# A change to a kernel

A Trainium2 kernel in Tile. Each change is traced through the code before it is run; then its result is given, and at the end why.

## The inputs

From the reference program:

~~~python
D_MODEL = 1024
BATCH = 1
SEQ = 512
DEPTH = 2
N_EVEN = (DEPTH + 1) // 2
N_ODD = DEPTH // 2
D_PLE = 256
EPS = 1e-6
CONV_GROUPS = 8
CONV_GROUP_DIM = 64
CONV_DIM = CONV_GROUPS * CONV_GROUP_DIM
CONV_WIDTH = 3
GMLP_HEADS = 8
GMLP_HEAD_DIM = 64
GMLP_DIM = GMLP_HEADS * GMLP_HEAD_DIM
GMLP_CHUNK = 128
EVEN_IN = 3 * CONV_DIM + 2 * GMLP_DIM
EVEN_MIX = CONV_DIM + GMLP_DIM
MLA_HEADS = 8
MLA_NOPE = 64
MLA_ROPE = 32
MLA_V = 64
MLA_QK = MLA_NOPE + MLA_ROPE
Q_LORA = 384
KV_LORA = 256
ROPE_THETA = 10000.0
ATTN_BLOCK = 128
MLSTM_HEADS = 4
MLSTM_QK = 64
MLSTM_V = 128
MLSTM_CHUNK = 64
ODD_IN = Q_LORA + KV_LORA + MLA_ROPE + 2 * MLSTM_HEADS * MLSTM_QK + 2 * MLSTM_HEADS * MLSTM_V + 2 * MLSTM_HEADS
ODD_MIX = MLA_HEADS * MLA_V + MLSTM_HEADS * MLSTM_V
D_FF = -(-8 * D_MODEL // (3 * 256)) * 256
DEPTH_2 = 1
GLA_HEADS = 4
GLA_DK_HEAD = 64
GLA_DV_HEAD = 128
GLA_DK = GLA_HEADS * GLA_DK_HEAD
GLA_DV = GLA_HEADS * GLA_DV_HEAD
GLA_GATE_RANK = 16
GLA_GATE_TAU = 16.0
def setup_inputs(seed=0):
    out = dict(first_inputs(seed))
    for name, value in second_inputs(seed + 1).items():
        if name != "x":
            out[name + "_2"] = value
    return out
def setup_inputs(seed=0):
    import zlib
    import numpy as np
    out = dict(_drawn_inputs(seed))
    spreads = {}
    factors = {'g_ple': 3.712,
     'ev_g_v': 3.423,
     'od_g_qa': 8.0,
     'od_g_kva': 7.628,
     'od_g_q': 8.0,
     'od_g_k': 8.0,
     'od_g_mh': 17.177,
     'gla_b_gate_2': 4.566,
     'gla_norm_2': 29.222,
     'swa_sinks_2': 64.0,
     'ffn_conv_b_2': 24.192,
     'norm_mix_pre_2': 3.241,
     'norm_mix_post_2': 6.798,
     'norm_ffn_pre_2': 4.791,
     'norm_ffn_post_2': 7.002,
     'gla_w_gate_up_2': 2.787,
     'pool_scale_2': 8.0,
     'w_branch_swa_2': 3.461}
    for name, (base, spread) in spreads.items():
        noise = np.random.default_rng([zlib.crc32(name.encode()), seed]).standard_normal(out[name].shape)
        drawn = base * np.exp(spread * noise) if base else spread * noise
        out[name] = __import__('jax').numpy.asarray(drawn.astype(out[name].dtype))
    for name, factor in factors.items():
        out[name] = (out[name] * factor).astype(out[name].dtype)
    return out
~~~

## The kernel

This version passes the check below. Parts that the changes do not touch are left out, as marked.

~~~python
import math
from contextlib import ExitStack
import numpy as np
import concourse.bass as bass
import concourse.tile as tile
from concourse import mybir
F32 = mybir.dt.float32
F32R = mybir.dt.float32r
BF16 = mybir.dt.bfloat16
I32 = mybir.dt.int32
AF = mybir.ActivationFunctionType
ALU = mybir.AluOpType
AX = mybir.AxisListType
P = 128
T = 512
NT = T // P
D = 1024
KD = D // P
FF = 2816
KF = FF // P
EPS = 1e-6
NEG = -1e30
def two_pi_parts():
    rest, parts = 2 * math.pi, []
    for _ in range(3):
# ... lines 26 to 31 left out
        self.parts, self.at, self.n = [], {}, 0
    def add(self, name, a):
        a = np.asarray(a)
        if a.shape[0] < P:
            a = np.concatenate([a, np.zeros((P - a.shape[0], a.shape[1]), a.dtype)])
        self.at[name] = (self.n, a.shape[1])
        self.parts.append(a)
        self.n += a.shape[1]
    def array(self):
        return np.ascontiguousarray(np.concatenate(self.parts, axis=1))
def constants():
    i = np.arange(P)
    f = np.float32
    tiles = {n: Cols() for n in ("base", "c0", "c1", "c2", "lev")}
# ... lines 46 to 74 left out
def prepare(a):
# ... lines 76 to 94 left out
    ql, kvl, kpe, mq, mk, mv, mo, mi, mf = np.split(w, np.cumsum([384, 256, 32, 256, 256, 512, 512, 4]).tolist(), axis=1)
    misc = np.zeros((D, P), w.dtype)
# ... lines 97 to 105 left out
    gq, gk, gv, gl, gr, sq, sk, sv, pu, gates = np.split(
# ... lines 107 to 109 left out
    sq = sq.reshape(D, 2, 4, 64).transpose(0, 2, 1, 3).reshape(D, 512)
# ... lines 111 to 125 left out
    c.add("w_conv", np.concatenate([col(a["ev_w_conv"][0][i]) for i in range(3)], axis=1))
# ... lines 127 to 133 left out
    rows = []
    for n in ("q", "k"):
        g = a[f"od_g_{n}"][0]
        c.add(f"g_{n}n", np.concatenate([g[:64], np.ones(32, g.dtype)])[:, None])
        rows += [g[64:], g[80:], g[64:80]]
    o["rope_g"] = np.ascontiguousarray(np.broadcast_to(np.concatenate(rows)[None], (P, 128)))
# ... lines 140 to 145 left out
    c.add("sink", np.broadcast_to(a["swa_sinks_2"][0][None], (P, 8)))
    for i in range(3):
        c.add(f"fconv{i}", col(a["ffn_conv_w_2"][0][i]))
    c.add("fconvb", col(a["ffn_conv_b_2"][0]))
    o["cols"] = c.array()
    where = {}
    for n, tl in constants().items():
        o[f"const_{n}"] = tl.array()
        where.update({m: (n, *v) for m, v in tl.at.items()})
    return o, c.at, where
FP32_COL = 1.67e-3
# ... lines 157 to 164 stand in the diff
class Flow:
    def __init__(self, banks, limits):
        self.t = 0.0
        self.events = {}
        self.ready = {}
        self.engine = {"v": 0.0, "s": 0.0, "g": 0.0, "d": 0.0}
        self.frees = []
        self.last = {}
        self.banks = banks
        self.wbufs = 6
        self.limits = limits
# ... lines 176 to 179 left out
    def add(self, gen, rank=None, cls=None):
        self.count += 1
        if rank is None:
            self.rank += 1
            rank = self.rank
        s = Stream(rank, self.count, gen, cls)
        i = len(self.pend)
        while i and (self.pend[i - 1].rank, self.pend[i - 1].seq) > (rank, self.count):
            i -= 1
        self.pend.insert(i, s)
    def op(self, eng, cost, outs, ins):
        start = max([self.engine[eng], self.t] + [self.ready.get(a, 0.0) for a in ins])
        end = start + cost
        self.engine[eng] = end
        for a in outs:
            self.ready[a] = end + 0.2
        for a in ins:
            self.last[a] = end
        return end
    def when(self, *aps):
        return max([self.t] + [self.ready.get(name_of(a), 0.0) for a in aps])
    def set(self, key, *aps):
        self.events[key] = self.when(*aps)
    def free_read(self, ps):
        self.frees.append((max(self.t, self.last[name_of(ps)]), 1))
    def free(self, n, *aps):
        self.frees.append((self.when(*aps), n))
    def ready_at(self, s):
        if not s.started and s.cls and self.running[s.cls] >= self.limits[s.cls]:
            return None
        if s.need is None:
            return s.at
        kind, arg = s.need
        at = s.at
        if kind == "wait":
            for k in arg:
                if k not in self.events:
                    return None
                at = max(at, self.events[k])
            return at
        if kind == "ready":
            return max([at] + [self.ready.get(a, 0.0) for a in arg])
        if kind == "wbuf":
            return at if self.wbufs else None
        free = self.banks
        if free >= arg:
            return at
        for w, n in sorted(self.frees):
            free += n
            if free >= arg:
                return max(at, w)
        return None
    def run(self):
        while self.pend:
# ... lines 234 to 236 left out
            for s in self.pend:
                r = self.ready_at(s)
                if r is None:
                    continue
# ... lines 241 to 281 left out
        self.rank, self.seq, self.gen, self.cls = rank, seq, gen, cls
        self.started, self.at, self.need = False, 0.0, None
# ... lines 284 to 290 left out
class Engine:
    READS = ("in_", "in0", "in1", "data", "data0", "data1", "mask", "scalar", "scalar1", "bias", "scale")
    def __init__(self, flow, key, eng, cost):
        self.flow, self.key, self.eng, self.cost = flow, key, eng, cost
    def __getattr__(self, op):
        def call(*a, **k):
# ... lines 297 to 301 left out
            if op == "dma_start":
                end = self.flow.op(self.key, c, [], [name_of(v) for v in ins])
# ... lines 304 to 326 left out
class Chunks(list):
    def __init__(self, flow, n):
        super().__init__([None] * n)
        self.flow = flow
        flow.count += 1
        self.id = flow.count
    def put(self, i, parts):
        self[i] = parts
        self.flow.set((self.id, i), *parts)
# ... lines 336 to 342 left out
HALVES = (slice(0, T // 2), slice(T // 2, T))
class Kernel:
# ... lines 345 to 349 left out
        self.tp = pool("tp", 61)
        self.sp = pool("sp", 40)
        self.wr = pool("wr", 3)
        self.wh = pool("wh", 6)
        self.wl = pool("wl", 6)
        self.ps = pool("ps", 8, space=bass.MemoryType.PSUM)
        self.cols_at, self.const_at = cols_at, const_at
        self.flow = Flow(8, {"unit": 4, "mla": 3, "mlstm": 2, "swa": 2, "gla": 2, "head": 3})
        self.V = Engine(self.flow, "v", nc.vector, vector_cost)
        self.S = Engine(self.flow, "s", nc.scalar, scalar_cost)
        self.G = Engine(self.flow, "g", nc.gpsimd, gpsimd_cost)
        self.add = self.flow.add
    def t(self, name, dt=F32, n=T):
        return self.tp.tile([P, n], dt, name=name, tag="t")
    def bank(self, name):
        return self.ps.tile([P, T], F32, name=name, tag="ps")
    def small(self, name, n=16):
        return self.sp.tile([P, 16], F32, name=name, tag="small")[:, :n]
    def c(self, name, i=0, n=1, rows=slice(0, P)):
        a, _ = self.cols_at[name]
        return self.cols[rows, a + i:a + i + n]
# ... lines 371 to 378 left out
        (eng or self.G).dma_start(out=t[:, :n], in_=src)
        self.const_tiles[name] = t
        return t
    def mul(self, out, a, b, op=ALU.mult):
        self.V.tensor_tensor(out=out, in0=a, in1=b, op=op)
    def stt(self, out, a, scalar, b, op0=ALU.mult, op1=ALU.mult):
        self.V.scalar_tensor_tensor(out=out, in0=a, scalar=scalar, in1=b, op0=op0, op1=op1)
    def ts(self, out, a, s1, s2=None, op0=ALU.mult, op1=None):
        k = {} if op1 is None else {"op1": op1}
        self.V.tensor_scalar(out=out, in0=a, scalar1=s1, scalar2=s2, op0=op0, **k)
    def act(self, out, x, f, **k):
        if self.pinned is not None and f in (AF.Exp, AF.Ln):
            with self.tc.issue_after(self.pinned):
                return self.S.activation(out=out, in_=x, func=f, **k)
        return self.S.activation(out=out, in_=x, func=f, **k)
    def pin(self, after=None):
# ... lines 395 to 401 left out
    def mm(self, out, a, b, start=True, stop=True):
        self.nc.tensor.matmul(out, a, b, start=start, stop=stop)
    def tr(self, out, x):
        self.nc.tensor.transpose(out, x, self.k("ident"))
    def raw_weights(self, src, n, name, parts=1):
        raw = self.wr.tile([P, 1024], F32, name=f"{name}_raw", tag="raw")
# ... lines 408 to 411 left out
    def weights(self, src, n=1024, name="w"):
        nc = self.nc
        raw, parts = self.early.pop(0) if self.early else self.raw_weights(src, n, name)
        hi = self.wh.tile([P, 1024], F32R, name=f"{name}_hi", tag="hi")
        lo = self.wl.tile([P, 1024], F32R, name=f"{name}_lo", tag="lo")
# ... lines 417 to 423 left out
    def split(self, src, name, put=None, scale=None, free=0):
        hi, lo = self.t(f"{name}_hi", F32R), self.t(f"{name}_lo", F32R)
        self.act(hi, src, AF.Copy, **({} if scale is None else {"scale": scale}))
        yield ("ready", hi)
        if scale is None:
            self.mul(lo, src, hi.bitcast(F32), ALU.subtract)
        else:
            self.stt(lo, src, scale, hi.bitcast(F32), ALU.mult, ALU.subtract)
        if free:
            self.flow.free(free, lo)
        put((hi, lo))
    def mm3(self, out, a, b, start, stop):
        mm = self.nc.tensor.matmul
        mm(out, a[0], b[0], start=start, stop=False)
        mm(out, a[0], b[1], start=False, stop=False)
        mm(out, a[1], b[0], start=False, stop=stop)
    def unit(self, src, xs, name, evac, waits=(), order=None):
        flow = self.flow
        order = list(order or range(len(xs)))
        ps = w = None
        for n, i in enumerate(order):
# ... lines 445 to 449 left out
            if n % 8 == 0:
                flow.wbufs += n > 0
                yield ("wbuf",)
                lo = 8 * (n // 8)
# ... lines 454 to 461 left out
        flow.ready[name_of(ps)] = flow.t
# ... lines 463 to 468 left out
        flow = self.flow
# ... lines 470 to 511 left out
    def tm_units(self, src, xs, name, evac, waits=()):
        shared = {}
        left = [2, 2]
        def one(half, pair):
            ps = None
            for j in range(2):
                t = 2 * pair + j
                ts = slice(t * P, (t + 1) * P)
                for kc in range(len(xs)):
# ... lines 521 to 527 left out
                    if (half, kc // 4) not in shared:
                        lo = kc // 4 * 4
# ... lines 530 to 547 left out
    def row_units(self, src, xs, cols, name, evac, waits=()):
        flow = self.flow
        whole = 2 * cols > 1024 or len(xs) * cols > 1024
        ws = {}
        left = [2 * NT if whole else NT] * 2
        def one(t, half):
            ts = slice(t * P, (t + 1) * P)
            ps = None
            for kc in range(len(xs)):
# ... lines 557 to 566 left out
                at = (half if whole else kc) * cols
# ... lines 568 to 579 left out
    def row_product(self, src, xs, name, evac, after):
        flow = self.flow
        n, last = len(xs), 6
        banks = {}
        every = [(t, half) for t in range(NT) for half in range(2)]
        def product(b, kc, w):
            t, half = b
            if b not in banks:
                yield ("bank",)
                banks[b] = self.bank(f"{name}{t}{half}")
            yield ("wait", xs.key(kc))
            self.mm3(banks[b], [v[:, t * P:(t + 1) * P] for v in xs[kc]], [v[:, half * T:(half + 1) * T] for v in w], kc == 0, kc == n - 1)
            yield ("pe", TRIPLE)
# ... lines 593 to 613 left out
        ws = {}
# ... lines 615 to 630 left out
        self.G.tensor_tensor(out=rc, in0=v, in1=self.mhalf[:, :n], op=ALU.pow)
# ... lines 632 to 679 left out
        def __init__(self, kern, gain, name, pool=False):
            super().__init__(kern, name, KD, D, pool)
            self.gain, self.xs, self.parts = gain, Chunks(kern.flow, KD), [None] * KD
        def put(self, i, x):
            kern = self.kern
            yield ("ready", x)
            yield from kern.split(x, f"{self.name}_xg{i}", lambda p: self.xs.put(i, p), kern.c(self.gain, i))
            sq = self.square(x)
            yield ("ready", sq)
            self.sum(sq)
# ... lines 690 to 721 left out
        for _ in range(WARM):
# ... lines 723 to 732 left out
    def out_proj(self, src, ys, gain, name, order=None):
# ... lines 734 to 742 left out
    def even_mixer(self, norm):
        d, flow = self.d, self.flow
        xs, r = norm.xs, norm.key("r")
        ys = Chunks(flow, 8)
        env = {}
        def consts():
            yield ("wait", xs.key(7))
            self.load_consts("c0", eng=self.nc.sync)
            ws = [self.t(f"w0s{i}") for i in range(2)]
# ... lines 752 to 765 left out
        done = [0] * NT
# ... lines 767 to 823 left out
        def mix(j):
            yield ("wait", "ws", *[("vh", t) for t in range(NT)])
            yield ("bank",)
            mx = self.bank(f"mix{j}")
# ... lines 828 to 853 left out
    def ffn(self, norm, l):
        d, flow = self.d, self.flow
        xs, r = norm.xs, norm.key("r")
        self.add(norm.finish())
        hs = Chunks(flow, KF)
        env = {}
# ... lines 860 to 885 left out
    def ple(self, norm, l):
        d, flow = self.d, self.flow
        xs, r = norm.xs, norm.key("r")
        nxt = self.Norm(self, "g_mix1" if l == 0 else "mix_pre", f"n3_{l}")
        pt = Chunks(flow, 2)
# ... lines 891 to 899 left out
        def proj(n0):
            w = None
            for n in range(n0, n0 + 4):
                yield ("wait", pt.key(0), pt.key(1))
# ... lines 904 to 940 left out
        self.G.dma_start(out=pi[:, :NT], in_=self.d["pos"])
        self.G.dma_start(out=g[:, :P], in_=self.d["rope_g"])
        yield ("ready", pi, g)
        pf = self.small("posf", NT)
        self.V.tensor_copy(out=pf, in_=pi[:, :NT])
# ... lines 946 to 979 left out
    def latent(self, n_tiles, gain, n, name, norm):
        flow = self.flow
# ... lines 982 to 989 left out
        def rest(ps, i):
            hi, lo, sq = self.t(f"{name}_hi{i}", F32R), self.t(f"{name}_lo{i}", F32R), self.t(f"{name}_sq{i}")
# ... lines 992 to 1019 left out
    def odd_mixer(self, norm):
        nc, d, flow = self.nc, self.d, self.flow
        xs, rk = norm.xs, norm.key("r")
        env = {}
        ys = Chunks(flow, 8)
        top = self.add
        def tables():
            yield ("wait", ("pp", 0, 2))
            cs = [self.load_consts(n) for n in ("c1", "c2")]
            yield ("ready", *cs)
            yield from self.rope_tables(env)
            idb = self.idb = self.cp.tile([P, P], BF16, name="ident_b")
            self.V.tensor_copy(out=idb, in_=self.k("ident"))
            neg = env["neg"] = self.t("neg_b", BF16)
# ... lines 1034 to 1044 left out
        def evac_misc(ps):
            misc = env["misc"] = self.t("misc")
# ... lines 1047 to 1087 left out
        mv = [None] * NT
        def evac_mv(t, half, ps):
            if mv[t] is None:
                v = self.t(f"mv{t}", n=520)
                mv[t] = v.rearrange("p (h d) -> p h d", d=130)
                self.V.memset(mv[t][:, :, 128:130], 1.0)
            self.act(mv[t][:, 2 * half:2 * half + 2, 0:128], ps.rearrange("p (h d) -> p h d", d=128), AF.Copy, scale=norm.rc[:, t:t + 1])
            flow.set(("mv", t, half), mv[t])
        def evac_mo(h):
            def f(ps):
                y = env["so", h] = self.t(f"so{h}")
                self.mul(y, ps, norm.r)
                flow.set(("mo", h), y)
            return f
        def sigmoids():
            yield ("wait", *[("mo", h) for h in range(4)])
# ... lines 1104 to 1106 left out
        Q, K, av = [None] * 8, [None] * 8, [None] * NT
        rows = {}
        evac_kv, fin_kv, kvl, ktot = self.latent(2, "g_kva", 256, "kvl", norm)
        evac_q, fin_q, ql, qtot = self.latent(3, "g_qa", 384, "ql", norm)
        heads3 = lambda a, n: a[:, :4 * n].rearrange("p (h d) -> p h d", d=n)
        per_head = lambda a, n: a.rearrange("p (h o) -> p h o", o=1).to_broadcast([P, 4, n])
        def head_rstd(ss, tot, t, ns, name, pool):
            m = 4 * len(ns)
            v, y = self.small(f"{name}_v", m), self.small(f"{name}_rc", m)
            for i, n in enumerate(ns):
                self.ts(v[:, 4 * i:4 * i + 4], ss[:, 4 * i:4 * i + 4], tot[n][:, t:t + 1], EPS, ALU.mult, ALU.add)
            if pool:
                self.G.tensor_tensor(out=y, in0=v, in1=self.mhalf[:, :m], op=ALU.pow)
            else:
                yield ("ready", v)
                self.act(y, v, AF.Ln)
                self.act(y, y, AF.Exp, scale=-0.5)
                yield ("ready", y)
                y2 = self.small(f"{name}_y2", m)
                self.mul(y2, y, y)
                self.stt(v, v, -0.5, y2)
                self.stt(y, v, 1.5, y, ALU.add, ALU.mult)
            yield ("ready", y)
# ... lines 1130 to 1142 stand in the diff
            yield ("ready", ss)
# ... lines 1144 to 1151 stand in the diff
            self.act(sq[:, :384], ps[:, :384], AF.Square)
            yield ("ready", sq)
            ss = self.small(f"qss{t}{half}", 8)
            s3 = heads3(sq, 96)
            self.V.tensor_reduce(out=ss[:, 0:4], in_=s3[:, :, 0:64], op=ALU.add, axis=AX.X)
            self.V.tensor_reduce(out=ss[:, 4:8], in_=s3[:, :, 64:96], op=ALU.add, axis=AX.X)
            yield ("ready", ss)
            rc = yield from head_rstd(ss, qtot, t, (64, 32), f"q{t}{half}", Q_POOL)
            qt = rows["q", t, half] = self.t(f"qt{t}{half}")
            q3 = heads3(qt, 96)
            self.stt(heads3(sq, 32), p3[:, :, 64:96], qtot["s"][:, t:t + 1], per_head(rc[:, 4:8], 32))
            self.stt(q3[:, :, 0:64], p3[:, :, 0:64], qtot["s"][:, t:t + 1], per_head(rc[:, 0:4], 64))
            flow.free_read(ps)
            yield ("wait", "tables")
            yield ("ready", sq)
            cos, sin = (v[:, t:t + 1].to_broadcast([P, 4, 32]) for v in env["qt"])
            self.rope(self.G, q3[:, :, 64:96], heads3(sq, 32), cos, sin, heads3(sq[:, P:], 32))
            flow.set(("q", t, half), qt)
        def k_rope():
            yield ("wait", "misc", "tables")
            misc = env.pop("misc")
            yield ("bank",)
            ps = self.bank("kpe")
            for t in range(NT):
                self.nc.tensor.transpose(ps[:, t * 32:(t + 1) * 32], misc[0:32, t * P:(t + 1) * P], self.k("ident", 0, 32, rows=32))
# ... lines 1177 to 1181 left out
            ss = self.small("kpe_ss", NT)
            self.V.tensor_reduce(out=ss, in_=sq, op=ALU.add, axis=AX.X)
            rc = self.rsqrt(ss, NT, 1.0 / 32, "kpe")
            yield ("ready", rc)
            self.mul(x, ps[:, :P].rearrange("p (t j) -> p t j", j=32), rc.rearrange("p (t o) -> p t o", o=1).to_broadcast([P, NT, 32]))
            flow.free_read(ps)
            self.rope(self.V, y, x, *env["kt"], b)
            yield ("ready", k)
            for half in range(2):
                for t in range(NT):
                    yield ("wait", ("kn", t, half))
                    kt = rows["k", t, half]
                    self.act(heads3(kt, 96)[:, :, 64:96], y[:, t:t + 1].to_broadcast([P, 4, 32]), AF.Copy)
                    flow.set(("k", t, half), kt)
        def turn(n, h, heads, gain):
            half = h // 4
            yield ("wait", *[(n, t, half) for t in range(NT)])
            yield ("bank",)
            ps = self.bank(f"{n}T{h}")
# ... lines 1201 to 1264 stand in the diff
            q, k = env["mqk", h // 2], env["mqk", 2 + h // 2]
            yield ("bank",)
            mr = self.bank(f"M{h}")
            for t in range(NT):
                self.tr(mr[:, t * P:(t + 1) * P], env["mcol"][:, 4 * t + h:4 * t + h + 1].to_broadcast([P, P]))
            yield ("pe", 0.44)
            sw = []
            for s in range(NT):
                n = T - s * P
                w = self.t(f"W{h}_{s}")
                self.act(w[:, :n], mr[:, s * P:], AF.Exp, scale=-1.0, bias=env["gcol"][:, 4 * s + h:4 * s + h + 1])
                if s == NT - 1:
                    flow.free(1, w)
                self.G.affine_select(out=w[:, :P], in_=w[:, :P], pattern=[[1, P]], compare_op=ALU.is_ge, fill=0.0, base=0, channel_multiplier=-1)
                sw.append(w)
            for s in range(NT):
                n = T - s * P
                yield ("ready", sw[s])
                yield ("bank",)
                ps = self.bank(f"S{h}_{s}")
                self.mm(ps[:, :n], k[a, s * P:(s + 1) * P], q[a, s * P:])
                yield ("pe", n * FP32_COL)
                self.stt(sw[s][:, :n], ps[:, :n], 0.125, sw[s][:, :n])
                flow.free(1, sw[s])
            den, dm, ss = self.small(f"den{h}", 4), self.small(f"dm{h}", 4), self.small(f"mss{h}", 4)
# ... lines 1290 to 1293 left out
            yield ("wait", *[("mv", t, h // 2) for t in range(NT)])
            for u in range(2):
                yield ("bank",)
                nb = self.bank(f"num{h}_{u}")[:, 0:260].rearrange("p (t d) -> p t d", d=130)
                for i in range(2):
                    t = 2 * u + i
                    for s in range(t + 1):
                        self.mm(nb[:, i, 0:129], sw[s][:, (t - s) * P:(t - s + 1) * P], mv[s][:, h, 0:129], s == 0, s == t)
# ... lines 1302 to 1304 left out
                banks.append(nb)
# ... lines 1306 to 1312 left out
            rs = self.rsqrt(ss, 4, 1.0 / 128, f"mh{h}")
# ... lines 1314 to 1324 left out
            tr = self.bank(f"mtr{h}")
# ... lines 1326 to 1344 left out
        k_units = self.row_units(d["w1_kv"], kvl, T, "kv", evac_k, (("tot", "kvl"),))
        q_units = self.row_units(d["w1_q"], ql, 384, "q", evac_qh, (("tot", "ql"),))
# ... lines 1347 to 1362 left out
    def second_mixer(self, norm):
        d, flow = self.d, self.flow
        xs, rk = norm.xs, norm.key("r")
        env = {}
        add = self.add
# ... lines 1368 to 1378 left out
        def scaled(name, scale=None):
# ... lines 1380 to 1398 left out
        def decay(j):
            yield ("wait", ("z2", "low"), "c2")
# ... lines 1401 to 1415 left out
            for t in range(NT):
                ts = slice(t * P, (t + 1) * P)
# ... lines 1418 to 1420 left out
        ya, yb, yc = Chunks(flow, 4), Chunks(flow, 4), Chunks(flow, 4)
# ... lines 1422 to 1425 left out
        def silus():
            yield ("wait", *[("z2", f"gr{c}") for c in range(4)], *[("attn", h) for h in range(4)], *[("wo", q) for q in range(NT)])
# ... lines 1428 to 1431 left out
        def sigmoid(i):
            yield ("wait", ("z2", f"gate{i}"), *[("sr", c) for c in range(4)])
# ... lines 1434 to 1470 left out
        flow = self.flow
# ... lines 1472 to 1489 left out
    def post(self, src, ys, after):
        flow = self.flow
# ... lines 1492 to 1494 left out
        def rows(t, half):
# ... lines 1496 to 1545 left out
    def last(self, src, ys, after):
        flow = self.flow
        xt, ys_g, env = self.x_rows, {}, {}
# ... lines 1549 to 1565 left out
    def gla(self, env, gv, ys):
        flow = self.flow
        levels = (64, 32, 16, 8, 4, 2, 1)
        blocks = lambda a, L: a.rearrange("p (n l) -> p n l", l=2 * L)
        tiles = lambda a: a.rearrange("p (t l) -> p t l", l=P)
        attn = [None] * 4
        qh, st = [None] * 2, [None] * 2
        def states(j):
            yield ("wait", ("b", j), ("z2", f"gk{j}"), ("z2", f"gq{j}"))
            b, gk, gq = env["b", j], env[f"gk{j}"], env[f"gq{j}"]
            b3 = tiles(b)
            e, k, last = self.t(f"eb{j}"), self.t(f"kd{j}"), self.small(f"el{j}", 4)
# ... lines 1578 to 1588 left out
            tr = self.bank(f"ktr{j}")
# ... lines 1590 to 1611 left out
        def level(j):
            yield ("wait", ("b", j), ("z2", f"gk{j}"), ("z2", f"gq{j}"), "lev")
            b, gk, gq = env["b", j], env[f"gk{j}"], env[f"gq{j}"]
            for i in range(2):
                a = attn[2 * j + i] = self.t(f"attn{2 * j + i}")
                self.G.memset(a, 0.0)
                rows = slice(64 * i, 64 * i + 64)
                yield ("bank",)
                ps = self.bank(f"diag{j}{i}")
                for t in range(NT):
                    ts = slice(t * P, (t + 1) * P)
# ... lines 1623 to 1626 left out
            heads = [slice(0, 64), slice(64, 128)]
# ... lines 1628 to 1630 left out
            for li, L in enumerate(levels):
# ... lines 1632 to 1648 left out
                for t in range(NT):
                    ts = slice(t * P, (t + 1) * P)
                    self.mm(ps[:, ts], zt[:, ts], zq[:, ts])
                yield ("pe", 0.86)
                for i in range(2):
                    m4 = self.k(f"m{L}").bitcast(I32).rearrange("p (o n l) -> p o n l", o=1, l=L).to_broadcast([P, NT, nt, L])
                    self.V.copy_predicated(halves(attn[2 * j + i]), m4, by_head(ps)[:, :, i])
                flow.free(1, attn[2 * j], attn[2 * j + 1])
            for i in range(2):
                flow.set(("attn", 2 * j + i), attn[2 * j + i])
        def out(h):
            j, rows = h // 2, slice(64 * (h % 2), 64 * (h % 2) + 64)
# ... lines 1661 to 1663 left out
            for t in range(NT):
                ts = slice(t * P, (t + 1) * P)
                self.mm(o[:, ts], attn[h][:, ts], gv[t][:, h * P:(h + 1) * P], True, t == 0)
                if t:
                    self.mm(o[:, ts], qh[j][rows, ts], st[j][rows, (t - 1) * P:t * P], False, True)
            yield ("pe", 1.55)
            on, oc = self.t(f"gon{h}"), self.t(f"goc{h}")
            self.act(on, o, AF.Square)
            yield ("ready", on)
            ss = self.small(f"gss{h}", 4)
            self.V.tensor_reduce(out=ss, in_=tiles(on), op=ALU.add, axis=AX.X)
            rs = self.rsqrt(ss, 4, 1.0 / 128, f"gn{h}")
            yield ("ready", rs)
            self.mul(tiles(on), tiles(o), rs.rearrange("p (t o) -> p t o", o=1).to_broadcast([P, NT, P]))
            flow.free(1, on)
# ... lines 1679 to 1681 left out
            tr = self.bank(f"gtr{h}")
            for t in range(NT):
                self.tr(tr[:, t * P:(t + 1) * P], on[:, t * P:(t + 1) * P])
            yield ("pe", 0.88)
            sr = env[f"gr{h}"]
            self.stt(sr, tr, self.c("gla_norm", h), sr)
            flow.free(1, sr)
            yield ("ready", sr)
            yield from self.split(sr, f"yga{h}", lambda p: ys.put(h, p))
        for j in range(2):
            self.add(states(j))
        for j in range(2):
            self.add(level(j))
        for h in range(4):
# ... lines 1696 to 1702 stand in the diff
            self.V.tensor_copy(out=neg[:, 0:P], in_=self.k("neg_prev"))
            self.V.tensor_copy(out=neg[:, P:2 * P], in_=self.k("neg_qk"))
            nsink = env["nsink"] = self.small("nsink", 8)
            self.ts(nsink, self.c("sink", 0, 8), -1.0)
            yield ("bank",)
            tr = self.bank("svtr")
# ... lines 1709 to 1719 stand in the diff
            k0 = 0 if qb else P
# ... lines 1721 to 1795 stand in the diff
        flow = self.flow
        yield ("wait", ("z2", f"pu{g}"), "lev")
        win = (2, 4, 8, 16)[g]
        u = s = env[f"pu{g}"]
        step = 1
        while step < win:
            s2 = self.t(f"pool{g}_{step}")
            self.V.tensor_copy(out=s2[:, 0:step], in_=s[:, 0:step])
            self.mul(s2[:, step:], s[:, step:], s[:, :T - step], ALU.add)
            s = s2
            step *= 2
            yield ("ready", s)
        self.mul(s[:, 0:16], s[:, 0:16], self.k("invcnt", 16 * g, 16))
        self.mul(s[:, 0:16], s[:, 0:16], u[:, 0:16], ALU.subtract)
        self.stt(s[:, 16:], s[:, 16:], 1.0 / win, u[:, 16:], ALU.mult, ALU.subtract)
        yield ("ready", s)
        yield ("bank",)
        ps = self.bank(f"poolo{g}")
        self.mm(ps, env["pw"][:, g * P:(g + 1) * P], s)
        yield ("pe", 0.86)
        yield from self.split(ps, f"yp{g}", lambda p: ys.put(g, p), self.c("pool_scale", g), free=1)
    def conv_ffn(self, norm):
        d, flow = self.d, self.flow
        xs, r = norm.xs, norm.key("r")
        self.add(norm.finish())
        hs = Chunks(flow, KF)
        env = {}
        def evac(i):
            def f(ps):
                u = self.t(f"cu{i}", n=T + 2)
                self.G.memset(u[:, 0:2], 0.0)
# ... lines 1827 to 1829 left out
        def conv(i, u):
            yield ("ready", u)
            a = self.t(f"cv{i}")
            self.act(a, u[:, 0:T], AF.Identity, scale=self.c("fconv0", i), bias=self.c("fconvb", i))
            yield ("ready", a)
            for k in (1, 2):
                self.stt(a, u[:, k:k + T], self.c(f"fconv{k}", i), a, ALU.mult, ALU.add)
# ... lines 1837 to 1868 left out
~~~

## The check

Each version is built for the chip and then run in the instruction-level simulator with its race detector on. The run must end, and the outputs must be finite and agree with the reference within bounds. A version can fail by a data race, a semaphore race, a deadlock, NaN or inf, wrong values, a read of memory that it has not written, or a refusal by the build. The simulator fills memory that was never written with NaN and refuses most reads of bytes that still belong to an earlier tile. Tile gives a tile its slot at its first write; tiles of one tag take their slots in the order in which the code first writes them, while other ready work may be reordered; a deadlock over slots is found when the kernel is built. The race detector takes semaphore waits and drains, with what follows from them, as order. Queue order serves between TensorE's matmuls and transposes, except in the row-tile case below; on another engine it does not order a compute instruction's write after an earlier compute instruction's read, whatever the distance. It also counts as data races, when nothing orders them, two engines on one PSUM bank and 32-partition quadrant, reads included; two matmuls from different row tiles of one tiling mode into one bank and quadrant; and two Pool instructions in which different Q7 cores both read or both write the same 16 partitions, the cores being counted from each operand's start partition. A wait on an engine's compute instruction covers its earlier compute instructions. Most reads of SBUF or PSUM bytes last written under another tensor's name are refused, padding included.

## Change 1, to the kernel above

~~~diff
--- before.py
+++ after.py
@@ -157,8 +157,8 @@
 TRIPLE = 0.648
 LEVEL_POOL = ()
 ODD_ORDER = """fin_kv fin_q gates k_rope turn:0 turn:1 mla:0 mla:1 mla:2 mla:3 mla:4 mla:5 mla:6 mla:7
-mlstm:0 mlstm:1 mlstm:2 mlstm:3 sigmoids kvl:0 kvl:1 ql:0 misc ql:1 ql:2 k_units:0 q_units:0 k_units:1 q_units:1
-mqk:0 mqk:2 mqk:1 mqk:3 mv mo:0 mo:1 mo:2 mo:3"""
+mlstm:0 mlstm:1 mlstm:2 mlstm:3 sigmoids kvl:0 kvl:1 ql:0 misc ql:1 ql:2 k_units:0 q_units:0 mqk:0 k_units:1 q_units:1
+mqk:2 mqk:1 mqk:3 mv mo:0 mo:1 mo:2 mo:3"""
 K_POOL, Q_POOL, TURN_DVE = True, False, 3
 WARM = 16
 START = [("c", 0), ("x", 0), ("w", 0), ("x", 1), ("x", 2), ("w", 1), ("x", 3), ("x", 4), ("w", 2), ("x", 5), ("x", 6), ("x", 7)]
@@ -1130,13 +1130,13 @@
             return y
         def evac_k(t, half, ps):
             if av[t] is None:
-                av[t] = self.t(f"av{t}")
+                av[t] = self.t(f"av{t}_hi", F32R), self.t(f"av{t}_lo", F32R)
             p3 = ps.rearrange("p (h d) -> p h d", d=P)
             sq = self.t(f"ksq{t}{half}")
             s3 = heads3(sq, 64)
             self.act(s3, p3[:, :, 0:64], AF.Square)
-            self.act(av[t][:, half * 256:(half + 1) * 256].rearrange("p (h d) -> p h d", d=64), p3[:, :, 64:P], AF.Copy, scale=ktot["s"][:, t:t + 1])
-            flow.set(("av", t, half), av[t])
+            hi, lo = (w[:, half * 256:(half + 1) * 256].rearrange("p (h d) -> p h d", d=64) for w in av[t])
+            self.act(hi, p3[:, :, 64:P], AF.Copy, scale=ktot["s"][:, t:t + 1])
             yield ("ready", sq)
             ss = self.small(f"kss{t}{half}", 4)
             self.V.tensor_reduce(out=ss, in_=s3, op=ALU.add, axis=AX.X)
@@ -1144,8 +1144,10 @@
             rc = yield from head_rstd(ss, ktot, t, (64,), f"k{t}{half}", K_POOL)
             kt = rows["k", t, half] = self.t(f"kt{t}{half}")
             self.stt(heads3(kt, 96)[:, :, 0:64], p3[:, :, 0:64], ktot["s"][:, t:t + 1], per_head(rc, 64))
+            flow.set(("kn", t, half), kt)
+            self.stt(lo, p3[:, :, 64:P], ktot["s"][:, t:t + 1], hi.bitcast(F32), ALU.mult, ALU.subtract)
             flow.free_read(ps)
-            flow.set(("kn", t, half), kt)
+            flow.set(("av", t, half), *av[t])
         def evac_qh(t, half, ps):
             p3 = heads3(ps, 96)
             sq = self.t(f"qsq{t}{half}")
@@ -1201,64 +1203,90 @@
             for t in range(NT):
                 self.tr(ps[0:96, t * P:(t + 1) * P], heads3(rows[n, t, half], 96)[:, h % 4])
             yield ("pe", 0.44)
-            y = heads[h] = self.t(f"{n}h{h}")
-            if h % 4 == TURN_DVE:
-                self.ts(y[0:96, :], ps[0:96, :], gain()[0:96, :])
-            else:
-                self.act(y[0:96, :], ps[0:96, :], AF.Copy, scale=gain()[0:96, :])
-            flow.free_read(ps)
-            flow.set((f"{n}h", h), y)
-        oc = [None] * 4
+            g = gain()[0:96, :]
+            hi, lo = self.t(f"{n}h{h}_hi", F32R)[0:96], self.t(f"{n}h{h}_lo", F32R)[0:96]
+            self.act(hi, ps[0:96, :], AF.Copy, scale=g)
+            yield ("ready", hi)
+            self.stt(lo, ps[0:96, :], g, hi.bitcast(F32), ALU.mult, ALU.subtract)
+            flow.free(1, lo)
+            heads[h] = hi, lo
+            flow.set((f"{n}h", h), lo)
+        obs = [None] * 4
+        rr = [None] * 4
         def mla(h):
             c, i = h // 2, h % 2
             yield ("wait", ("qh", h), ("kh", h))
+            if rr[c] is None:
+                rr[c] = self.small(f"rr{c}", 2 * NT)
+            rs, mx = self.small(f"rs{h}", NT), self.small(f"mx{h}", NT)
+            tiles = [self.t(f"p{h}_{k}") for k in range(3)]
+            p = {3: tiles[0], 2: tiles[1][:, 0:384], 0: tiles[1][:, 384:512], 1: tiles[2][:, 0:256]}
             for qb in reversed(range(NT)):
                 n = (qb + 1) * P
                 qs = slice(qb * P, n)
                 yield ("bank",)
                 s = self.bank(f"s{h}_{qb}")
-                self.mm(s[:, :n], Q[h][0:96, qs], K[h][0:96, :n], True, False)
+                self.mm3(s[:, :n], [w[:, qs] for w in Q[h]], [w[:, :n] for w in K[h]], True, False)
                 self.mm(s[:, qs], self.idb, env["neg"][:, :P], False, True)
-                yield ("pe", n * FP32_COL + 0.06)
-                mx, rs, rr = self.small(f"mx{h}_{qb}", 1), self.small(f"rs{h}_{qb}", 1), self.small(f"rr{h}_{qb}", 1)
-                self.V.tensor_reduce(out=mx, in_=s[:, :n], op=ALU.max, axis=AX.X, negate=True)
+                yield ("pe", 3 * max(n * 0.417e-3, 0.107) + 0.06)
+                self.V.tensor_reduce(out=mx[:, qb:qb + 1], in_=s[:, :n], op=ALU.max, axis=AX.X, negate=True)
                 yield ("ready", mx)
-                p = self.t(f"p{h}_{qb}")
-                self.act(p[:, :n], s[:, :n], AF.Exp, bias=mx, accum_out=rs)
-                flow.free(1, p)
-                yield ("ready", p)
-                self.V.reciprocal(out=rr, in_=rs)
+                self.act(p[qb], s[:, :n], AF.Exp, bias=mx[:, qb:qb + 1], accum_out=rs[:, qb:qb + 1])
+                flow.free(1, p[qb])
+            self.V.reciprocal(out=rr[c].rearrange("p (t i) -> p t i", i=2)[:, :, i], in_=rs)
+            yield ("ready", *tiles)
+            yield ("wait", *[("av", t, h // 4) for t in range(NT)])
+            ob = None
+            done = []
+            for kbs in ((0,), (1,), (2, 3)):
                 yield ("bank",)
-                pb = self.bank(f"pb{h}_{qb}")
-                for kb in range(qb + 1):
-                    self.tr(pb[:, kb * P:(kb + 1) * P], p[:, kb * P:(kb + 1) * P])
-                yield ("pe", 0.22 * (qb + 1))
-                pt = self.t(f"pt{h}_{qb}")
-                if h % 2:
-                    self.V.tensor_copy(out=pt[:, :n], in_=pb[:, :n])
-                else:
-                    self.act(pt[:, :n], pb[:, :n], AF.Copy)
-                flow.free(1, pt)
-                yield ("ready", pt)
-                yield ("wait", *[("av", t, h // 4) for t in range(qb + 1)])
-                yield ("bank",)
-                ob = self.bank(f"ob{h}_{qb}")
-                for kb in range(qb + 1):
-                    self.mm(ob[:, 0:64], pt[:, kb * P:(kb + 1) * P], av[kb][:, h * 64:(h + 1) * 64], kb == 0, kb == qb)
-                yield ("pe", 0.215 * (qb + 1))
-                if oc[c] is None:
-                    oc[c] = self.t(f"oc{c}")
-                self.ts(oc[c][:, qb * P + i * 64:qb * P + i * 64 + 64], ob[:, 0:64], rr)
-                flow.free(1, oc[c])
-            flow.set(("o", h), oc[c])
+                pb = self.bank(f"pb{h}_{kbs[0]}")
+                at = 0
+                parts = []
+                for kb in kbs:
+                    parts.append((kb, at))
+                    for qb in range(kb, NT):
+                        self.tr(pb[:, at:at + P], p[qb][:, kb * P:(kb + 1) * P])
+                        at += P
+                yield ("pe", 0.11 * at / P)
+                hi, lo = self.t(f"pt{h}_{kbs[0]}_hi", F32R), self.t(f"pt{h}_{kbs[0]}_lo", F32R)
+                self.act(hi[:, :at], pb[:, :at], AF.Copy)
+                yield ("ready", hi)
+                self.mul(lo[:, :at], pb[:, :at], hi[:, :at].bitcast(F32), ALU.subtract)
+                flow.free(1, lo)
+                done.append((hi, lo, parts))
+                if kbs[0] == 0:
+                    continue
+                if ob is None:
+                    if obs[c] is None:
+                        yield ("bank",)
+                        obs[c] = self.bank(f"ob{c}")
+                    ob = obs[c][64 * i:64 * i + 64]
+                for hi, lo, parts in done[-2:-1] if kbs[0] == 1 else done[-2:]:
+                    yield ("ready", lo)
+                    for kb, at in parts:
+                        n = T - kb * P
+                        v = [w[:, h * 64:(h + 1) * 64] for w in av[kb]]
+                        self.mm3(ob[:, kb * P:], v, (hi[:, at:at + n], lo[:, at:at + n]), kb == 0, kb == NT - 1)
+                        yield ("pe", 3 * max(n * 0.417e-3, 0.107) + 0.007)
+            flow.set(("o", h), rr[c])
         def mla_out(c):
             yield ("wait", ("o", 2 * c), ("o", 2 * c + 1))
+            y = self.t(f"yo{c}")
+            self.G.tensor_copy(out=y.rearrange("p (t i d) -> p t i d", t=NT, i=2), in_=rr[c].rearrange("p (t i d) -> p t i d", t=NT, d=1).to_broadcast([P, NT, 2, 64]))
+            yield ("ready", y)
             yield ("bank",)
-            tr = self.bank(f"otr{c}")
+            rep = self.bank(f"orep{c}")
             for qb in range(NT):
-                self.tr(tr[:, qb * P:(qb + 1) * P], oc[c][:, qb * P:(qb + 1) * P])
-            yield ("pe", 0.88)
-            yield from self.split(tr, f"yc{c}", lambda p: ys.put(c, p), free=1)
+                self.tr(rep[:, qb * P:(qb + 1) * P], y[:, qb * P:(qb + 1) * P])
+            yield ("pe", 0.44)
+            self.act(y, rep, AF.Copy)
+            flow.free(1, y)
+            yield ("ready", y)
+            self.mul(y, obs[c], y)
+            flow.free(1, y)
+            yield ("ready", y)
+            yield from self.split(y, f"yc{c}", lambda q: ys.put(c, q))
         def mlstm(h):
             a = slice(64 * (h % 2), 64 * (h % 2) + 64)
             yield ("wait", "gates", ("mqk", h // 2), ("mqk", 2 + h // 2))
@@ -1696,7 +1724,6 @@
             self.add(out(h), cls="gla")
     def swa(self, env, ys):
         flow = self.flow
-        oq = [None] * NT
         def prepare_v():
             yield ("wait", ("z2", "sv"), "c2")
             neg = env["negw"] = self.t("neg_w", BF16)
@@ -1709,11 +1736,14 @@
             for t in range(NT):
                 self.tr(tr[:, t * P:(t + 1) * P], env["sv"][:, t * P:(t + 1) * P])
             yield ("pe", 0.88)
-            v = env["svt"] = self.t("svt")
-            self.V.tensor_copy(out=v, in_=tr)
-            flow.free(1, v)
-            flow.set("svt", v, neg, nsink)
-        def block(qb, g):
+            hi, lo = env["svt"] = self.t("svt_hi", F32R), self.t("svt_lo", F32R)
+            self.act(hi, tr, AF.Copy)
+            yield ("ready", hi)
+            self.mul(lo, tr, hi.bitcast(F32), ALU.subtract)
+            flow.free(1, lo)
+            flow.set("svt", hi, lo, neg, nsink)
+        yo = [None] * 4
+        def block(qb):
             yield ("wait", "svt", ("z2", "sk"))
             sk, v, neg, nsink = env["sk"], env["svt"], env["negw"], env["nsink"]
             qs = slice(qb * P, (qb + 1) * P)
@@ -1721,75 +1751,87 @@
             n = 2 * P - k0
             nk = n // P
             ks = slice((qb - 1) * P + k0, (qb + 1) * P)
-            rows = slice(64 * g, 64 * g + 64)
-            nm, rs = self.small(f"nm{qb}{g}", 4), self.small(f"wrs{qb}{g}", 4)
-            hs = slice(4 * g, 4 * g + 4)
-            if oq[qb] is None:
-                oq[qb] = self.t(f"wo{qb}")
-            o4 = oq[qb].rearrange("p (c g d) -> p c g d", c=4, g=2)
-            yield ("bank",)
-            ob = self.bank(f"wob{qb}_{g}")
-            for u in range(2):
-                cs = slice(2 * u, 2 * u + 2)
-                yield ("wait", ("z2", f"sq{2 * u}"), ("z2", f"sq{2 * u + 1}"))
-                yield ("bank",)
-                s = self.bank(f"ws{qb}{g}{u}").rearrange("p (i k) -> p i k", i=2)[:, :, k0:]
-                for i in range(2):
-                    self.mm(s[:, i], env[f"sq{2 * u + i}"][rows, qs], sk[rows, ks], True, False)
-                    self.mm(s[:, i], self.idb, neg[:, k0:2 * P], False, True)
-                yield ("pe", 2 * n * FP32_COL + 0.2)
-                self.V.tensor_reduce(out=nm[:, cs], in_=s, op=ALU.max, axis=AX.X, negate=True)
-                self.mul(nm[:, cs], nm[:, cs], nsink[:, 4 * g + 2 * u:4 * g + 2 * u + 2], ALU.min)
-                yield ("ready", nm)
-                p = self.t(f"wp{qb}{g}{u}")
-                for i in range(2):
-                    c = 2 * u + i
-                    self.act(p[:, i * n:(i + 1) * n], s[:, i], AF.Exp, bias=nm[:, c:c + 1], accum_out=rs[:, c:c + 1])
-                flow.free(1, p)
-                yield ("ready", p)
-                yield ("bank",)
-                pb = self.bank(f"wpb{qb}{g}{u}")
-                for b in range(2 * nk):
-                    self.tr(pb[:, b * P:(b + 1) * P], p[:, b * P:(b + 1) * P])
-                yield ("pe", 0.44 * nk)
-                pt = self.t(f"wpt{qb}{g}{u}")
-                if u:
-                    self.V.tensor_copy(out=pt[:, :2 * n], in_=pb[:, :2 * n])
-                else:
-                    self.act(pt[:, :2 * n], pb[:, :2 * n], AF.Copy)
-                flow.free(1, pt)
-                yield ("ready", pt)
-                for i in range(2):
-                    c = 2 * u + i
-                    for b in range(nk):
-                        kb = qb - nk + 1 + b
-                        self.mm(ob[:, c * 64:c * 64 + 64], pt[:, (i * nk + b) * P:(i * nk + b + 1) * P],
-                                v[:, kb * P + 64 * g:kb * P + 64 * g + 64], b == 0, b == nk - 1)
-                yield ("pe", 0.43 * nk)
-            es = self.small(f"es{qb}{g}", 4)
-            self.mul(es, self.c("sink", 4 * g, 4), nm, ALU.add)
+            nm, rs, es = (self.small(f"{x}{qb}", 8) for x in ("nm", "wrs", "es"))
+            ps = [[self.t(f"wp{qb}{g}{u}") for u in range(2)] for g in range(2)]
+            for g in range(2):
+                rows = slice(64 * g, 64 * g + 64)
+                for u in range(2):
+                    h = 4 * g + 2 * u
+                    yield ("wait", ("z2", f"sq{2 * u}"), ("z2", f"sq{2 * u + 1}"))
+                    yield ("bank",)
+                    s = self.bank(f"ws{qb}{g}{u}").rearrange("p (i k) -> p i k", i=2)[:, :, k0:]
+                    for i in range(2):
+                        self.mm(s[:, i], env[f"sq{2 * u + i}"][rows, qs], sk[rows, ks], True, False)
+                        self.mm(s[:, i], self.idb, neg[:, k0:2 * P], False, True)
+                    yield ("pe", 2 * n * FP32_COL + 0.2)
+                    m = nm[:, h:h + 2]
+                    self.V.tensor_reduce(out=m, in_=s, op=ALU.max, axis=AX.X, negate=True)
+                    self.mul(m, m, nsink[:, h:h + 2], ALU.min)
+                    yield ("ready", nm)
+                    p = ps[g][u]
+                    for i in range(2):
+                        self.act(p[:, i * n:(i + 1) * n], s[:, i], AF.Exp, bias=m[:, i:i + 1], accum_out=rs[:, h + i:h + i + 1])
+                    flow.free(1, p)
+            self.mul(es, self.c("sink", 0, 8), nm, ALU.add)
             yield ("ready", es)
             self.act(es, es, AF.Exp)
             yield ("ready", es)
-            self.mul(rs, rs, es, ALU.add)
-            self.V.reciprocal(out=es, in_=rs)
-            self.mul(o4[:, :, g, :], ob[:, 0:256].rearrange("p (c d) -> p c d", c=4), es.rearrange("p (c o) -> p c o", o=1).to_broadcast([P, 4, 64]))
-            flow.free(1, oq[qb])
-            flow.set(("wo", qb, g), oq[qb])
-            if ("wo", qb, 1 - g) in flow.events:
-                flow.set(("wo", qb), oq[qb])
+            self.mul(es, rs, es, ALU.add)
+            self.V.reciprocal(out=es, in_=es)
+            wide = self.t(f"wes{qb}")
+            self.G.tensor_copy(out=wide.rearrange("p (c g o) -> p g c o", c=4, g=2), in_=es.rearrange("p (g c o) -> p g c o", g=2, o=1).to_broadcast([P, 2, 4, 64]))
+            ob = None
+            last = None
+            def product(g, b, hi, lo):
+                at = (qb - nk + 1 + b) * P + 64 * g
+                self.mm3(ob[64 * g:64 * g + 64], [w[:, at:at + 64] for w in v], (hi, lo), b == 0, b == nk - 1)
+            for g in range(2):
+                for b in range(nk):
+                    yield ("ready", *ps[g])
+                    yield ("bank",)
+                    pb = self.bank(f"wpb{qb}{g}{b}")
+                    for c in range(4):
+                        k = (c % 2 * nk + b) * P
+                        self.tr(pb[:, c * P:(c + 1) * P], ps[g][c // 2][:, k:k + P])
+                    yield ("pe", 0.44)
+                    hi, lo = self.t(f"wpt{qb}{g}{b}_hi", F32R), self.t(f"wpt{qb}{g}{b}_lo", F32R)
+                    self.act(hi, pb, AF.Copy)
+                    yield ("ready", hi)
+                    self.mul(lo, pb, hi.bitcast(F32), ALU.subtract)
+                    flow.free(1, lo)
+                    if ob is None:
+                        yield ("bank",)
+                        ob = self.bank(f"wob{qb}")
+                    if last is not None:
+                        yield ("ready", last[3])
+                        product(*last)
+                        yield ("pe", TRIPLE)
+                    last = g, b, hi, lo
+            yield ("ready", last[3])
+            product(*last)
+            yield ("pe", TRIPLE)
+            yield ("ready", wide)
+            yield ("bank",)
+            rep = self.bank(f"wrep{qb}")
+            for c in range(4):
+                self.tr(rep[:, c * P:(c + 1) * P], wide[:, c * P:(c + 1) * P])
+            yield ("pe", 0.44)
+            r = self.t(f"wr{qb}")
+            self.act(r, rep, AF.Copy)
+            flow.free(1, r)
+            yield ("ready", r)
+            for c in range(4):
+                if yo[c] is None:
+                    yo[c] = self.t(f"wy{c}")
+                self.mul(yo[c][:, qs], ob[:, c * P:(c + 1) * P], r[:, c * P:(c + 1) * P])
+            flow.free(1, *yo)
+            flow.set(("wo", qb), *yo)
         def out(c):
             yield ("wait", *[("wo", q) for q in range(NT)])
-            yield ("bank",)
-            tr = self.bank(f"wtr{c}")
-            for qb in range(NT):
-                self.tr(tr[:, qb * P:(qb + 1) * P], oq[qb][:, c * P:(c + 1) * P])
-            yield ("pe", 0.88)
-            yield from self.split(tr, f"yw{c}", lambda p: ys.put(c, p), free=1)
+            yield from self.split(yo[c], f"yw{c}", lambda p: ys.put(c, p))
         self.add(prepare_v())
         for qb in range(NT):
-            for g in range(2):
-                self.add(block(qb, g), cls="swa")
+            self.add(block(qb), cls="swa")
         for c in range(4):
             self.add(out(c))
     def pool(self, g, env, ys):
~~~

### Trace

1. The diff, hunk by hunk.
- Hunk 1: `mqk:0` moves earlier in `ODD_ORDER`; stream ranks only.
- Hunk 2: `av[t]` becomes a pair of F32R tiles, tag `t`; ScalarE writes `hi` from `p3[:, :, 64:P]`.
- Hunk 3: VectorE writes `lo`; event `("av", t, half)` moves behind it.
- Hunk 4: `turn` splits Q and K into F32R pairs on 96 partitions. `mla` uses `mm3`, packs `p` into three tiles, and accumulates transposed outputs in `obs[c][64 * i:64 * i + 64]`, tag `ps`. `mla_out` broadcasts `rr[c]` on GpSimd, transposes it into `rep`, and multiplies.
- Hunk 5: `oq` is removed.
- Hunk 6: `svt` becomes an F32R pair; `yo` is added; `block` loses `g`.
- Hunk 7: `block(qb)` covers both groups and accumulates into `ob[64 * g:64 * g + 64]` with `mm3`; new tiles `wide`, `rep`, `r`, `yo[c]`.

2. Is `av` complete before use? For half 0, columns 0:256 of `hi` are written by `self.act(hi, p3[:, :, 64:P], ...)`, and the same columns of `lo` by the later `stt`. Head h reads columns `h * 64:(h + 1) * 64`: h = 0 gives 0:64, h = 7 gives 448:512 in half 1. The stream waits on `("av", t, h // 4)` for all t, and that event is set after `lo`. The `stt` has one PSUM tensor input, one SBUF input and a pointer scalar, which VectorE can take.

3. `turn` and the score product. `hi`, `lo`, `ps[0:96, :]` and `g` all start at partition 0. For qb = 3, n = 512: stationary [96, 128], moving [96, 512], output [128, 512]. For qb = 0, n = 128. The first matmul of `mm3` carries start, and the mask matmul adds onto `s[:, qs]`, whose bits that group set. Shapes and flags agree.

4. Packing of `p`. `p[3]` is 512 wide, `p[2]` is `tiles[1][:, 0:384]`, `p[0]` is `tiles[1][:, 384:512]`, `p[1]` is 256 wide; each equals n for its qb. For kbs = (0,), four transposes give at = 512. For (1,), qb = 1..3 give at = 384. For (2, 3), kb = 2 fills 0:256 and kb = 3 fills 256:384. Every source `p[qb][:, kb * P:(kb + 1) * P]` has kb ≤ qb, so only written columns are read, and `hi[:, :at]` copies only written PSUM.

5. Are all products issued? At kbs[0] = 1, `done[-2:-1]` is kb = 0, n = 512, start true. At kbs[0] = 2, `done[-2:]` gives kb = 1 (n = 384, into `ob[:, 128:]`), kb = 2 (n = 256) and kb = 3 (at = 256, n = 128, stop). Query block qb receives kb = 0..qb, as causal attention needs.

6. Do the two heads of a pair disturb each other's accumulation? Head 2c writes partitions 0:64 and head 2c+1 partitions 64:128 of one bank. The Trainium skill, "PSUM — Partial Sum Buffer", states that a first matmul clears bits only on the quadrants it writes, and that groups in different quadrants of a bank are independent. Both heads contract over 128 rows, so no second row tile is involved. On values this layout is sound.

7. Is the operand legal for that output? The call is `self.mm3(ob[:, kb * P:], v, (hi[:, at:at + n], lo[:, at:at + n]), ...)`. Here `v` is F32R [128, 64], the moving pair is F32R, and for odd h `ob = obs[c][64:128]`. The same PSUM page notes that float32r matmuls force the column-group mask to 0xf, all four column groups. The Trainium skill, "TensorE: Matmul & The Clock Gate", states that the column tile position must equal the output's start partition in PSUM, and that the compiler refuses a mismatch. An output starting at partition 64 needs a column tile at 64, covering groups 2 and 3 only. A mask of all four groups describes a tile at column 0. The two demands cannot both hold for h = 1, 3, 5, 7. The body of `mm3` is printed and passes `out` straight to `self.nc.tensor.matmul`, with no fallback. Even heads start at partition 0 and are consistent. Odd heads give an instruction the hardware rules do not allow.

8. The same form in `swa`. `product` calls `self.mm3(ob[64 * g:64 * g + 64], [w[:, at:at + 64] for w in v], (hi, lo), ...)` with `v` the F32R `svt` pair. For g = 1 the output again starts at partition 64, in every block qb = 0..3. That is a second site of the conflict in step 7.

9. `mla_out`. `rr[c]` column 2t + i is written by the reciprocal of head 2c + i, and both `("o", ·)` events are awaited. `y` column t·128 + i·64 + d holds the factor; the transpose puts it on partition i·64 + d, column qb·128 + query, matching `obs[c]`. GpSimd reads and writes SBUF only, from partition 0. `self.mul(y, obs[c], y)` has one PSUM input. The bank taken once per pair is returned by the second `flow.free(1, y)`.

10. `swa` indices. For qb = 0: k0 = 128, n = 128, nk = 1, `ks` = 0:128, `at` = 64g. For qb = 2: nk = 2, `at` = 128 + 64g for b = 0 and 256 + 64g for b = 1. The transpose source k = (c % 2 · nk + b) · 128 lies within 0:2n, which the Exp wrote. All eight columns of `nm` and `rs` are written before `es`. `wide` column c·128 + g·64 + o holds the factor of head 4g + c, and its transpose matches partition g·64 + d of `ob`. `yo[c]` gets all four `qs` before `out(c)`. The event `("wo", qb)` that `silus` awaits is still set.

11. Bank conflicts and slots. Each `pb` bank, the `tr` bank of `swa` and the `ps` bank of `turn` is read by ScalarE and then by VectorE; the VectorE op reads `hi`, so it follows the ScalarE read. Tag `t` has 61 slots, and Q, K and `av` now hold 16 + 16 + 8 at most. The lines that add the `turn` and `mla` streams are left out, so the live total cannot be formed. Pool sizes are unchanged.

12. Weighing. Indexing, accumulation flags and ordering trace clean. The float32r matmul with output at partition 64 (steps 7 and 8) occurs on every schedule and is met while the kernel is built for the chip. A slot deadlock on tag `t` is possible but unshown, so it ranks below. The forecast is a refusal by the build.

Verdict before the run: the build refuses it (chance of passing: 30 in 100).

### Result

The version deadlocked.

~~~text
DeadlockException: Deadlock detected!
Tile mo1_hi_6372 (needed by I-6374, InstActivation from kernel.py::419) is waiting for a slot of tag 'hi' of pool 'wh' (bufs=6); all of that tag's slots are held by mo0_hi_6339, mqk3_hi_5441, mv_hi_5773, mv_hi_5811, mv_hi_6158, mv_hi_6223.
Tile p1_0_5280 (needed by I-5353, InstActivation from kernel.py::309) is waiting for a slot of tag 't' of pool 'tp' (bufs=61); all of that tag's slots are held by W0_0_5233, W0_1_5236, W0_2_5239, W0_3_5242, av0_hi_4585, av0_lo_4586, av1_hi_4599, av1_lo_4600, av2_hi_4632, av2_lo_4633, av3_hi_4651, av3_lo_4652, kh0_hi_4824, kh0_lo_4825, kh1_hi_4836, kh1_lo_4837, kh2_hi_4849, kh2_lo_4850, kh3_hi_4877, kh3_lo_4878, kh4_hi_5230, kh4_lo_5231, kh5_hi_5258, kh5_lo_5259, kh6_hi_5275, kh6_lo_5276, kh7_hi_5296, kh7_lo_5297, mqk0_4880, mqk2_5137, n3_0_r_4387, n3_0_xg0_hi_3960, n3_0_xg0_lo_3961, n3_0_xg1_h [cut]
Tile n4_o0_raw_6509 (needed by I-6510, InstDMACopy from kernel.py::410) is waiting for a slot of tag 'raw' of pool 'wr' (bufs=3); all of that tag's slots are held by mo1_raw_6370, mo2_raw_6403, mo3_raw_6436.
Tile s2_2_5380 (needed by I-5381, InstMatmult from kernel.py::437) is waiting for a slot of tag 'ps' of pool 'ps' (bufs=8); all of that tag's slots are held by mqk1_5139, qT5_5335, qT6_5343, qT7_5360, s0_2_5368, s1_2_5374, s1_3_5306, s2_3_5319.
If the tiles on a line above must be live at the same time, raise bufs= for their tag or give some of them another tag.
  line 1906, in kernel: with tile.TileContext(nc) as tc:
~~~

## Trying a fix

Step 11 suspected tag `t` but formed no total. The message says `p1_0` cannot get one of 61 slots; its holder list is cut. From the code, what must live then is 16 tiles `n3_0_xg`, `n3_0_r`, `neg_b`, 8 of `av`, 32 of Q and K in pairs, `mqk0`, `mqk2` and the four `W0` tiles: 64, before any `p`. The pairs in `turn` and `evac_k` set it off. `mo1_hi` waits in its turn, so the `xg` tiles are never released. `Flow` counts banks, not these slots. A repair can bound the live tiles in code order: project first, so `xg` ends; turn heads 4 to 7 after heads 0 to 3; start `mlstm` after `mla`; run two heads, each needing 3 `p` and 4 `pt` tiles. The new `swa` block holds up to nine such temporaries, so one block runs at a time.

~~~diff
--- before.py
+++ after.py
@@ -355,5 +355,5 @@
         self.ps = pool("ps", 8, space=bass.MemoryType.PSUM)
         self.cols_at, self.const_at = cols_at, const_at
-        self.flow = Flow(8, {"unit": 4, "mla": 3, "mlstm": 2, "swa": 2, "gla": 2, "head": 3})
+        self.flow = Flow(8, {"unit": 4, "mla": 2, "mlstm": 2, "swa": 1, "gla": 2, "head": 3})
         self.V = Engine(self.flow, "v", nc.vector, vector_cost)
         self.S = Engine(self.flow, "s", nc.scalar, scalar_cost)
@@ -1199,4 +1199,7 @@
             half = h // 4
             yield ("wait", *[(n, t, half) for t in range(NT)])
+            yield ("wait", *[(x, j) for x in ("mqk", "mo") for j in range(4)], *[("mv", t, j) for t in range(NT) for j in range(2)])
+            if half:
+                yield ("wait", *[("o", j) for j in range(4)])
             yield ("bank",)
             ps = self.bank(f"{n}T{h}")
@@ -1291,4 +1294,5 @@
             a = slice(64 * (h % 2), 64 * (h % 2) + 64)
             yield ("wait", "gates", ("mqk", h // 2), ("mqk", 2 + h // 2))
+            yield ("wait", *[("o", j) for j in range(8)])
             q, k = env["mqk", h // 2], env["mqk", 2 + h // 2]
             yield ("bank",)
~~~

Before the turns about 54 tiles live: 16 `xg`, `r`, `neg_b`, 8 `av`, 16 rows, 12 of `mqk`, `mv` and `mo`. With heads 0 and 1 running it is 45 + 14 = 59 of 61. The new waits could stall `Flow` if a left-out line makes a projection wait on attention, or if the output product takes banks early. The second mixer's total cannot be formed, and a second deadlock there may have been hidden. Chance of passing: 57 in 100.

The patched version was refused by the build.

~~~text
DOES NOT COMPILE: (Matmult: I-5762)Source Kernel "kernel:"File "kernel.py",line 437 [INTERNAL_ERROR] [NCC_IXCG864] ISA check failed
 6# 0x000055C929B5259B in bin/walrus_driver
[cut]
~~~

### A second try, on top of the first

The first try's fault is gone: the build now gets past slot allocation, and a fault that it hid shows. The message names `I-5762`, a Matmult from line 437, with an ISA check failed; the rest is cut. The deadlock message gave that same line for the `mm3` product into `s2_2`, so the matmul lies in `mm3`. It does not name the operands; the likely one is the product of step 7, whose float32r output starts at partition 64 for odd h. Step 8 has the same form for g = 1. Both came with the transposed accumulation. A repair that keeps these products in float32r has to start every such output at partition 0. Taking all 128 value columns, both heads or both groups, gives each its own full bank, of which only rows 64i or 64g onward are used. No data moves across partitions, and two banks are then returned.

~~~diff
--- before.py
+++ after.py
@@ -1215,5 +1215,5 @@
             heads[h] = hi, lo
             flow.set((f"{n}h", h), lo)
-        obs = [None] * 4
+        obs = [None] * 8
         rr = [None] * 4
         def mla(h):
@@ -1262,13 +1262,11 @@
                     continue
                 if ob is None:
-                    if obs[c] is None:
-                        yield ("bank",)
-                        obs[c] = self.bank(f"ob{c}")
-                    ob = obs[c][64 * i:64 * i + 64]
+                    yield ("bank",)
+                    ob = obs[h] = self.bank(f"ob{h}")
                 for hi, lo, parts in done[-2:-1] if kbs[0] == 1 else done[-2:]:
                     yield ("ready", lo)
                     for kb, at in parts:
                         n = T - kb * P
-                        v = [w[:, h * 64:(h + 1) * 64] for w in av[kb]]
+                        v = [w[:, c * P:(c + 1) * P] for w in av[kb]]
                         self.mm3(ob[:, kb * P:], v, (hi[:, at:at + n], lo[:, at:at + n]), kb == 0, kb == NT - 1)
                         yield ("pe", 3 * max(n * 0.417e-3, 0.107) + 0.007)
@@ -1287,6 +1285,8 @@
             flow.free(1, y)
             yield ("ready", y)
-            self.mul(y, obs[c], y)
-            flow.free(1, y)
+            for i in range(2):
+                a = slice(64 * i, 64 * i + 64)
+                self.mul(y[a], obs[2 * c + i][a], y[a])
+            flow.free(2, y)
             yield ("ready", y)
             yield from self.split(y, f"yc{c}", lambda q: ys.put(c, q))
@@ -1785,9 +1785,9 @@
             wide = self.t(f"wes{qb}")
             self.G.tensor_copy(out=wide.rearrange("p (c g o) -> p g c o", c=4, g=2), in_=es.rearrange("p (g c o) -> p g c o", g=2, o=1).to_broadcast([P, 2, 4, 64]))
-            ob = None
+            ob = []
             last = None
             def product(g, b, hi, lo):
-                at = (qb - nk + 1 + b) * P + 64 * g
-                self.mm3(ob[64 * g:64 * g + 64], [w[:, at:at + 64] for w in v], (hi, lo), b == 0, b == nk - 1)
+                at = (qb - nk + 1 + b) * P
+                self.mm3(ob[g], [w[:, at:at + P] for w in v], (hi, lo), b == 0, b == nk - 1)
             for g in range(2):
                 for b in range(nk):
@@ -1804,7 +1804,7 @@
                     self.mul(lo, pb, hi.bitcast(F32), ALU.subtract)
                     flow.free(1, lo)
-                    if ob is None:
+                    if len(ob) == g:
                         yield ("bank",)
-                        ob = self.bank(f"wob{qb}")
+                        ob.append(self.bank(f"wob{qb}_{g}"))
                     if last is not None:
                         yield ("ready", last[3])
@@ -1828,6 +1828,8 @@
                 if yo[c] is None:
                     yo[c] = self.t(f"wy{c}")
-                self.mul(yo[c][:, qs], ob[:, c * P:(c + 1) * P], r[:, c * P:(c + 1) * P])
-            flow.free(1, *yo)
+                for g in range(2):
+                    a = slice(64 * g, 64 * g + 64)
+                    self.mul(yo[c][a, qs], ob[g][a, c * P:(c + 1) * P], r[a, c * P:(c + 1) * P])
+            flow.free(2, *yo)
             flow.set(("wo", qb), *yo)
         def out(c):
~~~

Every float32r product then writes 128 partitions from partition 0, and the rows read are those the multiplies used before. A pair holds two banks in place of one; with two heads running at most three are held, within the 8 that `Flow` counts. The message named no operand, so the 96-row score product stays a weaker suspect. Values and races have not been checked yet, but indexing traced clean. Chance of passing: 77 in 100.

The patched version passed the check.

The pass confirms that the two faults are gone; it was not run on a chip. The patch cures both, at the cost of overlap: turns follow every projection, `mlstm` follows all eight heads, and one `swa` block runs at a time. That may be more order than needed, as no gate or limit was tested alone. `Flow` still counts no `t` slots. Counting all 32 Q and K tiles in "what must live then" is false, and so is the total of 64: the message lists the 16 of K, but `qT7_5360` comes after `I-5353`, so at least the Q pair of head 7 was not yet written. The `xg` and projection counts guess at left-out lines. "at most three are held" is false: a finished pair keeps two banks until `mla_out`.

## Why change 1 failed

The rule that decides the deadlock is the check's own: a tile gets its slot at its first write, in the order in which the code writes the tiles of a tag. The most tiles of the tag that must be live at once under that order, even after other ready work has been reordered, must therefore fit `bufs`. Nothing enforced this before the change, since `Flow` counts banks and weight buffers; the kernel was protected by smaller demand, with at most 4 + 8 + 8 slots for `av`, K and Q in place of 8 + 16 + 16.

The second fault rests on two rules that the trace took from the Trainium skill, in "PSUM — Partial Sum Buffer" and "TensorE: Matmul & The Clock Gate". A float32r matmul uses all four column groups, and the column tile has to match the partition where the output starts. The printed lines of the earlier kernel show no float32r product that starts at partition 64. The pass after all such outputs moved to partition 0 agrees with this, but the message names no operand, and the same patch widened the stationary operand from 64 to 128 columns, so the runs do not tell the start from the width.

On a chip. The build stops while the instructions are being ordered, so no program exists and nothing reaches a chip.

The trace in hindsight. Step 11 stopped at 40 slots: "the live total cannot be formed". A near total was printed. `Norm.put` splits eight chunks into 16 `t` tiles, and `ODD_ORDER` ranks `mv` and `mo` last, so these can stay live beside the 40: 56 as an upper bound. With `"mla": 3` and three `p` tiles per head from `for k in range(3)`, the same bound reaches 65, above 61, before any `pt`, `W` or `mqk` tile is counted. Step 12 should have ranked this first.

Steps 7 and 8 found what is very likely the second fault. The order was what the forecast missed: the deadlock over slots is found before the instructions are checked, so the refusal showed only once the deadlock was gone. In the patched version each head in `mla` and each group in `swa` has a whole bank from partition 0, and it passes.

To carry over. When a change turns long-lived tiles into hi/lo pairs under a shared tag, add up every tile of that tag that can be live together, including inputs that lower-ranked streams still need, and compare with `bufs`. Check also whether a holder of a PSUM bank needs a new slot of that tag before it can release the bank. A changed dtype needs its own check: a float32r output should start at partition 0.
